# A change to a kernel

A Trainium2 kernel in raw Bass. Each change is traced through the code before it is run; then its result is given, and at the end why.

## The inputs

From the reference program:

~~~python
D_MODEL = 1024
BATCH = 1
SEQ = 256
DEPTH = 2
CONV_WIDTH = D_MODEL // 2
CONV_GROUPS = 8
CONV_KERNEL = 31
N_HEADS = 8
HEAD_DIM = 64
N_KV_HEADS = 2
GQA = N_HEADS // N_KV_HEADS
ATTN_WIDTH = N_HEADS * HEAD_DIM
KV_WIDTH = N_KV_HEADS * HEAD_DIM
MIX_WIDTH = CONV_WIDTH + ATTN_WIDTH
N_BRANCH = 3
IN_WIDTH = 2 * CONV_WIDTH + ATTN_WIDTH + 6 * KV_WIDTH + N_HEADS * N_BRANCH
CMP_BLOCK = 32
CMP_STRIDE = 16
CMP_HIDDEN = 256
SEL_BLOCK = 64
SEL_TOPK = 8
WINDOW = 512
Q_BLOCK = 128
FORCE_BONUS = 1e4
NEG_INF = -1e30
D_FF = 2816
N_EXPERTS = 8
TOP_K = 2
D_FF_EXPERT = 3584
N_DENSE = (DEPTH + 1) // 2
N_MOE = DEPTH // 2
EPS = 1e-6
kernel_name = "hymba_conformer_nsa_moe_block"
_drawn_inputs = setup_inputs
def setup_inputs(seed: int = 0) -> dict:
    key = jax.random.key(seed)
    ks = jax.random.split(key, 32)
    def nrm(k, shape, scale):
        return jax.random.normal(k, shape, jnp.float32) * scale
    L, Dh = DEPTH, HEAD_DIM
    return {
        "x": nrm(ks[0], (BATCH, SEQ, D_MODEL), 1.0),
        "attn_norm_g": 1.0 + nrm(ks[1], (L, D_MODEL), 0.02),
        "w_in": nrm(ks[2], (L, D_MODEL, IN_WIDTH), D_MODEL ** -0.5),
        "conv_dw_w": nrm(ks[3], (L, CONV_KERNEL, CONV_WIDTH), CONV_KERNEL ** -0.5),
        "conv_dw_b": nrm(ks[4], (L, CONV_WIDTH), 0.02),
        "conv_ln_g": 1.0 + nrm(ks[5], (L, CONV_WIDTH), 0.02),
        "conv_ln_b": nrm(ks[6], (L, CONV_WIDTH), 0.02),
        "q_norm_g": 1.0 + nrm(ks[7], (L, Dh), 0.02),
        "k_norm_g": 1.0 + nrm(ks[8], (L, N_BRANCH, Dh), 0.02),
        "cmp_pos_k": nrm(ks[9], (L, CMP_BLOCK, Dh), 0.1),
        "cmp_pos_v": nrm(ks[10], (L, CMP_BLOCK, Dh), 0.1),
        "cmp_k_w1": nrm(ks[11], (L, CMP_BLOCK * Dh, CMP_HIDDEN), (CMP_BLOCK * Dh) ** -0.5),
        "cmp_k_b1": nrm(ks[12], (L, CMP_HIDDEN), 0.02),
        "cmp_k_w2": nrm(ks[13], (L, CMP_HIDDEN, Dh), CMP_HIDDEN ** -0.5),
        "cmp_k_b2": nrm(ks[14], (L, Dh), 0.02),
        "cmp_v_w1": nrm(ks[15], (L, CMP_BLOCK * Dh, CMP_HIDDEN), (CMP_BLOCK * Dh) ** -0.5),
        "cmp_v_b1": nrm(ks[16], (L, CMP_HIDDEN), 0.02),
        "cmp_v_w2": nrm(ks[17], (L, CMP_HIDDEN, Dh), CMP_HIDDEN ** -0.5),
        "cmp_v_b2": nrm(ks[18], (L, Dh), 0.02),
        "w_out": nrm(ks[19], (L, MIX_WIDTH, D_MODEL), MIX_WIDTH ** -0.5),
        "ffn_norm_g": 1.0 + nrm(ks[20], (L, D_MODEL), 0.02),
        "dense_w1": nrm(ks[21], (N_DENSE, D_MODEL, D_FF), D_MODEL ** -0.5),
        "dense_w3": nrm(ks[22], (N_DENSE, D_MODEL, D_FF), D_MODEL ** -0.5),
        "dense_w2": nrm(ks[23], (N_DENSE, D_FF, D_MODEL), D_FF ** -0.5),
        "router_w": nrm(ks[24], (N_MOE, D_MODEL, N_EXPERTS), D_MODEL ** -0.5),
        "moe_w1": nrm(ks[25], (N_MOE, N_EXPERTS, D_MODEL, D_FF_EXPERT), D_MODEL ** -0.5),
        "moe_w3": nrm(ks[26], (N_MOE, N_EXPERTS, D_MODEL, D_FF_EXPERT), D_MODEL ** -0.5),
        "moe_w2": nrm(ks[27], (N_MOE, N_EXPERTS, D_FF_EXPERT, D_MODEL), D_FF_EXPERT ** -0.5),
    }
def setup_inputs(seed=0):
    import zlib
    import numpy as np
    out = dict(_drawn_inputs(seed))
    spreads = {}
    factors = {'q_norm_g': 2.689,
     'k_norm_g': 4.149,
     'cmp_pos_k': 3.113,
     'cmp_k_b1': 8.0,
     'cmp_k_b2': 6.557,
     'cmp_v_b1': 2.822,
     'cmp_v_b2': 3.737}
    for name, (base, spread) in spreads.items():
        noise = np.random.default_rng([zlib.crc32(name.encode()), seed]).standard_normal(out[name].shape)
        drawn = base * np.exp(spread * noise) if base else spread * noise
        out[name] = __import__('jax').numpy.asarray(drawn.astype(out[name].dtype))
    for name, factor in factors.items():
        out[name] = (out[name] * factor).astype(out[name].dtype)
    return out
~~~

## The kernel

This version passes the check below. Parts that the changes do not touch are left out, as marked.

~~~python
from contextlib import ExitStack
import concourse.bass as bass
from concourse import mybir
P = 128
BANK = 512
ALU = mybir.AluOpType
ACT = mybir.ActivationFunctionType
F32 = mybir.dt.float32
F32R = mybir.dt.float32r
I32 = mybir.dt.int32
AX_X = mybir.AxisListType.X
NEG = -1e30
EPS = 1e-6
def hymba_trunk(nc, x, w_in, cmp_k_w1, cmp_v_w1, w_out, dense_w1, dense_w3, dense_w2,
                moe_w1, moe_w3, moe_w2, small, rows, router, out):
    S, D = x.shape
    L = w_in.shape[0]
    CONV = w_out.shape[1] // 2
    HD, KV, G = 64, 2, 4
# ... lines 20 to 24 left out
    MC = CPAD + NCMP
    HID = cmp_k_w1.shape[2]
    FD = dense_w1.shape[1]
# ... lines 28 to 33 stand in the diff
    ZA = w_in.shape[2] - 2 * CONV
    AW = H * HD
    KC0, VC0, KS0, VS0, KW0, VW0, GL0 = [AW + i * KV * HD for i in range(7)]
# ... lines 37 to 39 left out
    assert NT == 2 and NH == 2 and S <= 512 and FE % BANK == 0 and FD % P == 0 and L == 2
    sizes = [("attn_g", KD), ("ffn_g", KD), ("conv_w", CC * TAPS), ("conv_b", CC), ("ln_g", CC), ("ln_b", CC),
# ... lines 42 to 53 left out
    for l in range(L):
# ... lines 55 to 75 left out
    CHUNK = tuple(sum(SUBS[:c]) for c in range(BLOCKS))
# ... lines 77 to 103 left out
        return ((0, 1),) if lanes is SHARED else tuple((n,) for n in range(len(lanes)))
# ... lines 105 to 171 left out
    with ctx:
        def sb(name, shape, dt=F32):
            return ctx.enter_context(nc.sbuf_tensor(name, shape, dt))
        def sem(name):
            return ctx.enter_context(nc.semaphore(name))
# ... lines 177 to 183 left out
        x_sb = sb("x_sb", [P, NT, D])
        hn = sb("hn", [P, NT, D])
# ... lines 186 to 189 left out
        ident = sb("ident", [P, P])
        before = sb("before", [P, P])
        ones = sb("ones", [P, P])
# ... lines 193 to 200 left out
        rms = sb("rms", [P, 2])
# ... lines 202 to 211 left out
        tie = sb("tie", [P, E])
# ... lines 213 to 287 left out
        h_rows = sb_e("h_rows", [P, NT, D])
# ... lines 289 to 295 left out
        key, rank, room, extra = sb_e("key", [P, E]), sb_e("rank", [P, E]), sb_e("room", [P, E]), sb_e("extra", [P, E])
# ... lines 297 to 303 left out
        bank = [ctx.enter_context(nc.psum_tensor(f"bank{b}", [P, BANK], F32)) for b in range(8)]
# ... lines 305 to 311 left out
        ss_ready, ms_ready, rms_ready, hn_ready = sem("ss_ready"), sem("ms_ready"), sem("rms_ready"), sem("hn_ready")
        hT_psum, hT_ready = sem("hT_psum"), sem("hT_ready")
# ... lines 314 to 338 left out
        wo_psum, x_ready = sem("wo_psum"), sem("x_ready")
        w_hi_ready, w_lo_ready, w_used = sem("w_hi_ready"), sem("w_lo_ready"), sem("w_used")
        hTs_hi, hTs_ready = sem("hTs_hi"), sem("hTs_ready")
# ... lines 342 to 349 stand in the diff
        sg_ready, act_ready = sem("sg_ready"), sem("act_ready")
        actT_psum, actT_ready = sem("actT_psum"), sem("actT_ready")
        sel_ready, own_psum, own_ready = sem("sel_ready"), sem("own_psum"), sem("own_ready")
# ... lines 353 to 361 left out
        def source(kind, l, c):
            if kind == "win":
                n = min(BANK, w_in.shape[2] - c * BANK)
                return w_in[l, :, c * BANK:c * BANK + n].rearrange("(k p) n -> p k n", p=P), KD, n
# ... lines 366 to 368 left out
            if kind == "wout":
                return w_out[l, :, c * BANK:(c + 1) * BANK].rearrange("(k p) n -> p k n", p=P), KD, BANK
# ... lines 371 to 437 left out
        def wait_part(eng, j, key):
# ... lines 439 to 459 left out
        ZDUP_BANK, HID_BANK, KC_BANK, CS_BANK = (6, 7), 2, 6, 7
# ... lines 461 to 463 left out
        PT_BANK = ((0, 7), (4, 5), (4, 6), (5, 6), (5, 6), (0, 7))
        WO_BANK = ((4, 3), (2, 5))
# ... lines 466 to 472 stand in the diff
            for i in range(NT):
                sp.dma_start(x_sb[:, i, :], x[i * P:(i + 1) * P, :]).then_inc(x_loaded[i], 16)
            tenant = {}
            for key in stream:
                if key in slot_of:
                    n = slot_of[key]
                    parts, dst, arrived = (2 * (n % SLOTS), 2 * (n % SLOTS) + 1), slot(n), slot_arrived[n % SLOTS]
                else:
                    t = piece_of[key]
                    parts, dst, arrived = (place(t),), raw(t), piece_arrived[t % RAW]
                for before_it in dict.fromkeys(tenant[q] for q in parts if q in tenant):
                    sp.wait_ge(*last_read(before_it))
                tenant.update({q: key for q in parts})
                src, k, m = source(*key)
                dst = dst[:, 0:k * m].rearrange("p (k n) -> p k n", k=k)
                if key in halved:
                    sp.dma_start(dst[:, :, 0:S], src[:, :, 0:S]).then_inc(glu_arrived[0], 16)
                    if key[2] == 1:
                        for c in range(2):
                            sp.dma_start(view("win", key[1], c)[:, :, S:BANK],
                                         source("win", key[1], c)[0][:, :, S:BANK]).then_inc(glu_arrived[1], 16)
                else:
                    sp.dma_start(dst, src).then_inc(arrived, 16)
# ... lines 496 to 498 left out
            def fetch(w, s, lanes, kind, c, at):
                w1, w3, w2 = w
                if kind == "e2" and split_end(lanes, c) and at >= 2 * SUBS[c] - 2:
                    f = CHUNK[c] * FB + 2 * (2 * SUBS[c] - 2)
                    h, k, n = ((0, 0, 4), (1, 0, 2), (1, 2, 2))[at - (2 * SUBS[c] - 2)]
                    src = w2[f * P:(f + 4) * P, h * BANK:(h + 1) * BANK].rearrange("(p k) n -> p k n", k=4)[:, k:k + n, :]
                    dst = part(s)[:, 0:n * BANK].rearrange("p (k n) -> p k n", k=n)
                elif kind == "e2":
                    f = CHUNK[c] * FB + 2 * at
                    src = w2[f * P:(f + 2) * P, :].rearrange("(p k) n -> p k n", k=2)
                    dst = part(s).rearrange("p (k n) -> p k n", k=2)
                else:
                    n = SUBS[c] * BANK
                    src = (w1 if kind == "e1" else w3)[:, at, CHUNK[c] * BANK:CHUNK[c] * BANK + n]
                    dst = part(s)[:, 0:n]
                sp.dma_start(dst, src).then_inc(part_arrived[s], 16)
            for t in range(TURNS):
                w = {}
                for m, (kind, c, half, who) in enumerate(FETCH[t], PARTS[0][t]):
                    s, _, after = PLACE[m]
                    if after is not None:
                        sp.wait_ge(w_used, BASE + after)
                    elif s in tenant:
                        sp.wait_ge(*last_read(tenant[s]))
                    elif s < 2 * SLOTS + 2 * SPLIT:
                        sp.wait_ge(o_psum, NT * L)
# ... lines 525 to 531 stand in the diff
                        else:
                            sp.wait_ge(order_ready, 1)
                            r = RANKS[t][who]
                            w[who] = weights(sp.value_load(order_i[0:1, r:r + 1], min_val=0, max_val=E - 1))
                    fetch(w[who], s, LANES[t], kind, c, half)
            sp.wait_ge(trips_ready, 1)
            more = sp.value_load(trips_i[0:1, 0:1], min_val=0, max_val=1)
            with sp.If(more > 0):
                freed = [last_uses(WHOLE)[key] for key in FETCH_AGAIN]
                sp.wait_ge(w_used, BASE + USES[0][TURNS])
                with sp.Fori(0, E) as j:
                    w = weights(j)
                    for m, (kind, c, half, _) in enumerate(FETCH_AGAIN):
                        if m >= RING_AGAIN:
                            sp.wait_ge(w_used, nth(j, USES, BASE + freed[m - RING_AGAIN]))
                        else:
                            last = m + RING_AGAIN * (FILLED_AGAIN[m] - 1)
                            sp.wait_ge(w_used, nth(j, USES, BASE + freed[last] - USES[1]))
                        fetch(w, m % RING_AGAIN, WHOLE, kind, c, half)
                sp.wait_ge(added, FOUR[0][TURNS] + E * FOUR[1])
            for q in range(NT * NH):
                n, i = divmod(q, NT)
                sp.wait_ge(added, FOUR[0][TURNS - 1] + q + 1)
                sp.dma_start(out[i * P:(i + 1) * P, n * BANK:(n + 1) * BANK],
                             x_sb[:, i, n * BANK:(n + 1) * BANK]).then_inc(stored, 16)
            sp.wait_ge(stored, 16 * NT * NH)
        @block.gpsimd
        def _(pl):
            nc.gpsimd.memset(ident[:], 0.0).then_inc(const_step, 1)
            nc.gpsimd.memset(ones[:], 1.0).then_inc(const_step, 1)
# ... lines 562 to 575 left out
            pl.wait_ge(const_step, 12)
            nc.gpsimd.memset(tie[:, 0:1], float(16 * S * E)).then_inc(tie_ready, 1)
# ... lines 578 to 587 left out
            for n, p0 in enumerate((0, HD)):
                pl.wait_ge(const_ready, 5 + n)
                blk = group_mean[p0:p0 + HD, HD - p0:2 * HD - p0]
                nc.gpsimd.memset(blk, 0.0).then_inc(const_ready, 1)
            pl.wait_ge(const_ready, 7)
# ... lines 593 to 595 left out
            for l in range(L):
                def norm(m):
                    for i in range(NT):
                        pl.wait_ge(ms_ready, NT * m + i + 1)
                        nc.gpsimd.tensor_tensor(rms[:, i:i + 1], ss[:, i:i + 1], minus_half[:, 0:1],
                                                ALU.pow).then_inc(rms_ready, 1)
                def squares(h):
                    pl.wait_ge(centred_ready, 2 * l + h + 1)
                    part = slice(2 * h, 2 * h + 2)
                    nc.gpsimd.tensor_tensor(u[:, part, PAD:], y[:, part, :], y[:, part, :],
                                            ALU.mult).then_inc(squares_ready, 1)
                def deviations(h):
                    pl.wait_ge(var_ready, 2 * l + h + 1)
                    c = slice(LN0 + 8 * h, LN0 + 8 * h + 8)
                    nc.gpsimd.tensor_tensor(rstat[:, c], stat[:, c], minus_half[:, 0:8], ALU.pow).then_inc(rvar_ready, 1)
                def qk_deviations(i):
                    pl.wait_ge(stat_ready, NT * l + i + 1)
                    nc.gpsimd.tensor_tensor(rstat[:, 12 * i:12 * i + 12], stat[:, 12 * i:12 * i + 12],
                                            minus_half[:, 0:12], ALU.pow).then_inc(rstat_ready, 1)
                def compressed_deviations():
                    pl.wait_ge(cstat_ready, l + 1)
                    nc.gpsimd.tensor_tensor(cstat[0:MC, 1:2], cstat[0:MC, 0:1], minus_half[0:MC, 0:1],
                                            ALU.pow).then_inc(rcstat_ready, 1)
                def weighted(n, kv):
                    i, b, h0, nh = units[n]
                    keys = (i + 1) * P
                    pl.wait_ge(scale_ready, kv_count(l, n, kv))
                    p3 = probs[n][:, kv, :].rearrange("p (h k) -> p h k", h=nh)
                    nc.gpsimd.tensor_tensor(p3, p3, pscale[:, n, kv, 0:nh].unsqueeze(2).to_broadcast([P, nh, keys]),
                                            ALU.mult).then_inc(p_ready, 1)
# ... lines 626 to 640 left out
                weighted(4, 1)
                weighted(5, 0)
                weighted(5, 1)
# ... lines 644 to 650 stand in the diff
        @block.scalar
        def _(sc):
            sc.dma_start(par[:], small.rearrange("l p n -> p l n")).then_inc(par_loaded, 16)
# ... lines 654 to 657 left out
            def square_sum(m, i, n):
                if m == 0:
                    sc.wait_ge(x_loaded[i], 16)
                else:
                    sc.wait_ge(x_ready, 4 * (m - 1) + NH * i + n + 1)
                part = slice(n * BANK, (n + 1) * BANK)
                nc.scalar.activation(hn[:, i, part], x_sb[:, i, part], ACT.Square, scale=D ** -0.5,
                                     accum_out=half_ms[:, i, n:n + 1]).then_inc(ss_ready, 1)
            def square_sums(m):
                for i in range(NT):
                    for n in range(NH):
                        square_sum(m, i, n)
            def high_part(t):
# ... lines 671 to 673 left out
                nc.scalar.copy(split_part(0, t), raw(t)).then_inc(w_hi_ready, 1)
            sc.wait_ge(const_ready, 7)
            nc.scalar.copy(ident_r[:], ident[:]).then_inc(mask_ready, 1)
            nc.scalar.copy(causal_r[:], causal[:]).then_inc(mask_ready, 1)
            for l in range(L):
                square_sums(2 * l)
                if l == 0:
# ... lines 681 to 683 left out
                    sc.wait_ge(act_step, L)
                def evacuate_z(c, i):
                    w = min(BANK, ZA - c * BANK)
                    sc.wait_ge(z_psum, 6 * l + Z_COUNT[c][i])
                    nc.scalar.copy(z[:, i, c * BANK:c * BANK + w], bank[Z_BANK[c][i]][:, 0:w]).then_inc(z_ready, 1)
                def z_high(c, part):
# ... lines 690 to 694 left out
                    nc.scalar.copy(z_hi[part], view("win", l, 2 + c)[:, 4 * part:4 * part + 4, :]).then_inc(z_hi_ready, 1)
# ... lines 696 to 701 left out
                def doubled(i):
                    sc.wait_ge(z_ready, 6 * l + Z_COUNT[1][i])
                    src = z[:, i, KC0:KC0 + 4 * HD].rearrange("p (a d) -> p a d", a=4)
                    nc.scalar.copy(zdup[:, i], src.unsqueeze(2).to_broadcast([P, 4, 2, HD])).then_inc(zdup_ready, 1)
# ... lines 706 to 709 left out
                def finished_q(i):
                    sc.wait_ge(qkT_psum, 4 * l + Q_TURN[i])
                    nc.scalar.activation(qT[:, :, i * P:(i + 1) * P], bank[Q_BANK[i]][:].rearrange("p (g t) -> p g t", g=G),
                                         ACT.Copy, scale=q_gain[:, l:l + 1]).then_inc(qkT_ready, 1)
                def finished_k(i):
                    sc.wait_ge(qkT_psum, 4 * l + K_TURN[i])
                    for b in range(2):
                        nc.scalar.activation(kT[:, b, i * P:(i + 1) * P], bank[K_BANK[i]][:, b * P:(b + 1) * P],
                                             ACT.Copy, scale=p_(l, "k_g", 1 + b)).then_inc(qkT_ready, 1)
# ... lines 719 to 734 left out
                def evacuate_cpT(i):
                    sc.wait_ge(cpT_psum, NT * l + i + 1)
                    nc.scalar.copy(cpT[0:2 * CPAD, i, :], bank[CPT_BANK[i]][0:2 * CPAD, :]).then_inc(cpT_ready, 1)
                def evacuate_pT(n, kv):
                    i, b, h0, nh = units[n]
                    sc.wait_ge(pT_psum, kv_count(l, n, kv))
                    src = bank[PT_BANK[n][kv]][:]
                    if i == 0:
                        nc.scalar.copy(probsT_early[:, kv, b, :], src).then_inc(pT_ready, 1)
                    else:
                        nc.scalar.copy(probsT[:, kv, b, :, h0 * P:(h0 + nh) * P],
                                       src.rearrange("p (k n) -> p k n", k=2)).then_inc(pT_ready, 1)
# ... lines 747 to 754 left out
                def attention_high(i, h):
                    sc.wait_ge(hT_ready, 4 * (2 * l) + 2 * i + h + 1)
                    part = (slice(None), slice(4 * h, 4 * h + 4), slice(i * P, (i + 1) * P))
                    nc.scalar.copy(aT_hi[part], hT[part]).then_inc(aT_hi_ready, 1)
# ... lines 759 to 854 left out
                if l == 0:
                    for g in range(NDG + 1):
                        if g >= 1:
# ... lines 858 to 860 left out
                            nc.scalar.copy(dact_hi[:, (g - 1) % 2].rearrange("p a t -> p (a t)"),
# ... lines 862 to 868 left out
                        if g + 1 < NDG:
                            high_part(piece_of["d1", 0, g + 1])
                            high_part(piece_of["d3", 0, g + 1])
# ... lines 872 to 878 stand in the diff
            def gathered(j, lanes, q):
                sc.wait_ge(xs_psum, nth(j, FOUR, q + 1))
                width = len(lanes) * P
                nc.scalar.copy(xs[:, 2 * q:2 * q + 2, 0:width],
# ... lines 883 to 888 left out
            def turned(j, lanes, c, group):
                for sub in range(SUBS[c]):
                    for n in group:
                        sc.wait_ge(actT_psum, nth(j, STEPS, turn_step(lanes, c, n, sub) + 1))
                        nc.scalar.copy(actT[:, n, sub % 2 * BANK:(sub % 2 + 1) * BANK],
                                       bank[turn_bank(j, c, n, sub)][:]).then_inc(actT_ready, 1)
            def own_slots(j, n):
                sc.wait_ge(own_psum, nth(j, OWN, n + 1))
                b = bank[banks(j, ("e2", 0, 0))[n]]
                nc.scalar.copy(selT[:, n, :], b[:, 0:S]).then_inc(own_ready, 1)
                nc.scalar.copy(slot_weight[:, n:n + 1], b[:, S:S + 1]).then_inc(own_ready, 1)
# ... lines 900 to 915 left out
            sc.wait_ge(trips_ready, 1)
# ... lines 917 to 924 left out
        def _(dv):
            steps = [0]
            def link(ins):
                steps[0] += 1
                ins.then_inc(dve_step, 1)
                dv.wait_ge(dve_step, steps[0])
# ... lines 931 to 935 left out
            def mean_square(m, i):
                dv.wait_ge(ss_ready, NH * (NT * m + i + 1))
                V.tensor_scalar(ss[:, i:i + 1], half_ms[:, i, 0:1], half_ms[:, i, 1:2], EPS, ALU.add,
                                ALU.add).then_inc(ms_ready, 1)
            def scaled_rows(m, i):
                dv.wait_ge(rms_ready, NT * m + i + 1)
                V.tensor_scalar(hn[:, i, :], x_sb[:, i, :], rms[:, i:i + 1], None, ALU.mult).then_inc(hn_ready, 1)
            def normalise(m):
                if m > 0:
                    dv.wait_ge(dense_done, 1)
                    for n in range(NH):
                        add_to_x(2 * n, 0, n).then_inc(x_ready, 1)
                mean_square(m, 0)
                if m > 0:
                    dv.wait_ge(w_used, BASE)
                    for n in range(NH):
                        add_to_x(2 * n + 1, 1, n).then_inc(x_ready, 1)
# ... lines 953 to 960 left out
            def gained(m, i, h=None):
                l, ffn = divmod(m, 2)
                gain = p_(l, "ffn_g" if ffn else "attn_g", 0, KD)
                for h in range(2) if h is None else (h,):
                    q = 2 * i + h
                    dv.wait_ge(hT_psum, 4 * m + q + 1)
                    V.tensor_tensor(hT[:, 4 * h:4 * h + 4, i * P:(i + 1) * P],
                                    bank[TR_BANK[m % 2][q]][:].rearrange("p (k t) -> p k t", k=4),
                                    gain[:, 4 * h:4 * h + 4].unsqueeze(2).to_broadcast([P, 4, P]),
                                    ALU.mult).then_inc(hT_ready, 1)
# ... lines 971 to 978 left out
            def eidx_less():
                V.tensor_scalar(eidx[:], eidx[:], -float(E), None, ALU.add).then_inc(eidx_ready, 1)
            for l in range(L):
                if l == 0:
                    normalise(0)
                def glu(c):
                    dv.wait_ge(sig_ready, CC * l + c + 1)
                    V.tensor_tensor(u[:, c, PAD:], bank[GLU_BANK[c]][:, 0:S], sig[:, c % 2, :], ALU.mult).then_inc(u_ready, 1)
                def conv_taps(c0, taps):
                    if taps[0] == 0:
                        dv.wait_ge(u_ready, CC * l + c0 + 2)
                    for tap in taps:
                        for c in (c0, c0 + 1):
                            w = p_(l, "conv_w", c * TAPS + tap)
                            if tap == 0:
                                V.tensor_scalar(y[:, c, :], u[:, c, 0:S], w, p_(l, "conv_b", c), ALU.mult,
                                                ALU.add).then_inc(conv_step, 1)
                            else:
                                dv.wait_ge(conv_step, conv_n[0] - 1)
                                V.scalar_tensor_tensor(out=y[:, c, :], in0=u[:, c, tap:tap + S], scalar=w,
                                                       in1=y[:, c, :], op0=ALU.mult,
                                                       op1=ALU.add).then_inc(conv_step, 1)
# ... lines 1001 to 1015 left out
                def blocks(a):
                    dv.wait_ge(blk_clear, l + 1)
                    dv.wait_ge(zdup_psum, 2 * l + a + 1)
                    for kv in range(KV):
                        for q in range(2):
                            r = slice(q * HD, (q + 1) * HD)
                            src = bank[ZDUP_BANK[a]][r, kv * S:(kv + 1) * S].rearrange("p (c o e) -> p c o e", e=2, o=8)
                            for half in range(2):
                                dst = blkT[r, a, 8 * half:8 * half + 8, kv * CPAD:kv * CPAD + NCMP]
                                V.tensor_tensor(dst, src[:, half:half + NCMP, :, q].rearrange("p c o -> p o c"),
                                                par[r, l, col["pos"] + a * LP + 8 * half:
                                                    col["pos"] + a * LP + 8 * half + 8].unsqueeze(2)
                                                .to_broadcast([HD, 8, NCMP]), ALU.add).then_inc(blk_ready, 1)
                def square_sums_z(i):
# ... lines 1030 to 1032 left out
                    V.tensor_scalar(stat[:, i * 12:(i + 1) * 12], stat[:, i * 12:(i + 1) * 12], 1.0 / HD, EPS,
                                    ALU.mult, ALU.add).then_inc(stat_ready, 1)
# ... lines 1035 to 1071 left out
                def scaled_probs(n, kv):
# ... lines 1073 to 1079 left out
                    V.tensor_tensor(sc_, sc_, gv, ALU.mult).then_inc(scale_ready, 1)
# ... lines 1081 to 1085 left out
                def variances(h):
                    dv.wait_ge(var_psum, 2 * l + h + 1)
                    V.tensor_scalar(stat[:, LN0 + 8 * h:LN0 + 8 * h + 8], bank[VAR_BANK[h]][:, 0:8], EPS, None,
                                    ALU.add).then_inc(var_ready, 1)
                def group_normed(h):
                    dv.wait_ge(rvar_psum, 2 * l + h + 1)
                    part = y[:, 2 * h:2 * h + 2, :]
                    V.tensor_tensor(part, part, bank[DEV_BANK[h]][:].rearrange("p (c t) -> p c t", c=2),
                                    ALU.mult).then_inc(yn_ready, 1)
# ... lines 1095 to 1103 left out
                def compressed_probs():
# ... lines 1105 to 1115 left out
                    V.tensor_tensor(cflat, cflat, crs[:].unsqueeze(2).to_broadcast([P, NT * H, NCMP]),
                                    ALU.mult).then_inc(cp_ready, 1)
                m = 2 * l + 1
                def projected(i, n):
                    dv.wait_ge(wo_psum, 4 * l + NH * i + n + 1)
                    add_to_x(WO_BANK[i][n], i, n).then_inc(x_ready, 1)
# ... lines 1122 to 1232 left out
                group_normed(1)
                if l == 0:
                    low_part(piece_of["d3", 0, 0])
# ... lines 1236 to 1256 stand in the diff
                            dv.wait_ge(dact_hi_ready, g)
                            V.tensor_tensor(dact_lo[:, (g - 1) % 2].rearrange("p a t -> p (a t)"),
                                            dact[:, (g - 1) % 2, :],
# ... lines 1260 to 1265 left out
                        if g < NDG:
                            dv.wait_ge(dsg_ready, g + 1)
                            dv.wait_ge(w_used, piece_of["d3", 0, g] + 1)
                            V.tensor_tensor(dact[:, g % 2, :], dsg[:, g % 2, :], bank[6 + g % 2][:],
                                            ALU.mult).then_inc(dact_ready, 1)
# ... lines 1271 to 1273 left out
            def r_(a):
                return rt[:, a]
            def bc(v):
# ... lines 1277 to 1283 stand in the diff
                link(V.tensor_tensor(r_(tmp), r_(tmp), eidx[:], ALU.mult))
                link(V.tensor_reduce(idx, r_(tmp), AX_X, ALU.min))
                link(V.tensor_tensor(r_(onehot), eidx[:], bc(idx), ALU.is_equal))
            first_max(logits, rv[:, 0, :], 1, 2, rv[:, 4, :])
            link(V.scalar_tensor_tensor(out=r_(3), in0=r_(1), scalar=-3e38, in1=logits, op0=ALU.mult, op1=ALU.add))
            first_max(r_(3), rv[:, 1, :], 4, 2, rv[:, 5, :])
            V.tensor_tensor(r_(5), r_(1), r_(4), ALU.add).then_inc(chosen_ready, 1)
            V.tensor_tensor(rv[:, 2, :], rv[:, 1, :], rv[:, 0, :], ALU.subtract).then_inc(lse_ready, 1)
            dv.wait_ge(chosen_ready, 1)
# ... lines 1293 to 1302 stand in the diff
            link(V.tensor_tensor(perm[:], rank[:].unsqueeze(1).to_broadcast([P, E, E]),
                                 rank_at[:].unsqueeze(2).to_broadcast([P, E, E]), ALU.is_equal))
# ... lines 1305 to 1310 stand in the diff
                link(V.tensor_reduce(dst, moved[:], AX_X, ALU.add))
            in_order(pos_tab[:, :, 0:E], r_(9))
            def chosen_slots(slots, numbers, column):
# ... lines 1314 to 1333 left out
            dv.wait_ge(lexp_ready, 1)
# ... lines 1335 to 1353 left out
            V.tensor_copy(trips_i[:], mcount[:, 0:1]).then_inc(trips_ready, 1)
            dv.wait_ge(trips_ready, 1)
            def gated(j, lanes, c, n):
                dv.wait_ge(w_used, up_done(j, lanes, "e3", c, n))
                for sub in range(SUBS[c]):
                    dv.wait_ge(sg_ready, nth(j, STEPS, step(lanes, c, n, sub) + 1))
                    cols = slice(sub * BANK, (sub + 1) * BANK)
                    V.tensor_tensor(act[n][:, cols], act[n][:, cols], bank[banks(j, ("e3", c, n))[sub]][:],
                                    ALU.mult).then_inc(act_ready, 1)
            def summing(j, lanes, c, n, halves=range(NH)):
                for h in halves:
# ... lines 1365 to 1370 left out
                    if c == 0:
                        V.tensor_scalar(ye[:, n, cols], b[:], slot_weight[:, n:n + 1], None,
                                        ALU.mult).then_inc(summed, 1)
                    else:
                        dv.wait_ge(summed, nth(j, SUMS, sums(lanes, c - 1, n) + h + 1))
                        V.scalar_tensor_tensor(out=ye[:, n, cols], in0=b[:], scalar=slot_weight[:, n:n + 1],
                                               in1=ye[:, n, cols], op0=ALU.mult, op1=ALU.add).then_inc(summed, 1)
# ... lines 1378 to 1408 left out
        def _(pe):
            T = nc.tensor
            pe.wait_ge(const_ready, 7)
            def keep_busy(b, n):
# ... lines 1413 to 1423 stand in the diff
                    if upper and n == KD // 2:
                        pe.wait_ge(*upper)
                    last = T.matmul(dst, lhs(k), rhs(k), start=(n == 0), stop=(n == len(chunks) - 1))
                return last
            for l in range(L):
                if l > 0:
                    keep_busy(4, 12)
                transpose_rows(2 * l, 0)
                if l > 0:
                    pe.wait_ge(x_ready, 4 * (2 * l - 1) + 1)
                    keep_busy(0, 6)
                transpose_rows(2 * l, 1)
                pe.wait_ge(hT_ready, 4 * (2 * l) + 3)
                def z_product(c, i):
# ... lines 1438 to 1441 left out
                    if c == 2:
                        product(dst, lambda k: hT[:, k, r], lambda k: w[:, k, :], range(KD)).then_inc(z_psum, 1)
# ... lines 1444 to 1507 left out
                def transpose_ck():
                    pe.wait_ge(kcn_ready, l + 1)
                    T.transpose(bank[KC_BANK][:, P:P + MC], kcn[0:MC].rearrange("p e d -> p (e d)"),
                                ident[0:MC, 0:MC]).then_inc(kcT_psum, 1)
# ... lines 1512 to 1598 left out
                A_PART, B_PART, O_PART = (0, 1), (2, 3), tuple(range(CC, KD))
                def project(i, n, chunks):
                    w = view("wout", l, n)
                    for k in chunks:
                        last = T.matmul(bank[WO_BANK[i][n]][:], mixT[:, k, i * P:(i + 1) * P], w[:, k, :],
                                        start=(k == 0), stop=(k == B_PART[-1]))
                    if chunks == B_PART:
                        last.then_inc(wo_psum, 1)
# ... lines 1607 to 1702 left out
                project(0, 1, O_PART)
# ... lines 1704 to 1710 left out
                project(1, 1, A_PART)
# ... lines 1712 to 1717 left out
                pe.wait_ge(mix_ready, NT * l + 2)
                project(1, 0, O_PART)
                pe.wait_ge(conv_mix, CC * l + 4)
# ... lines 1721 to 1730 stand in the diff
                                        start=(k == 0), stop=(k == KD - 1))
                    return last
                def token_rows(i):
                    for h in range(2):
                        for k in range(4):
                            last = T.transpose(bank[HBACK_BANK[2 * i + h]][:, k * P:(k + 1) * P],
                                               hT[:, 4 * h + k, i * P:(i + 1) * P], ident[:])
# ... lines 1738 to 1753 stand in the diff
                    pe.wait_ge(hTs_ready, 3)
                    def up(kind, g):
                        t = piece_of[kind, 0, g]
# ... lines 1757 to 1759 left out
                        hi, lo = split_views(t, KD)
                        for f in range(2):
                            dst = bank[(4 if kind == "d1" else 6) + g % 2][:, f * S:(f + 1) * S]
                            c = slice(f * P, (f + 1) * P)
                            for k in range(KD):
                                if k == KD // 2:
# ... lines 1766 to 1768 left out
                                last = T.matmul(dst, lo[:, k, c], hT_hi[:, k, :], start=False, stop=(k == KD - 1))
                        last.then_inc(w_used, 1)
                    def down(g):
# ... lines 1772 to 1775 left out
                        order = [(f, n, i) for f in range(2) for n in range(NH) for i in range(NT)]
                        if g == NDG - 1:
                            order.sort(key=lambda o: o[2])
                        for f, n, i in order:
# ... lines 1780 to 1785 left out
                            if end and (n, i) == (NH - 1, 0):
                                last.then_inc(dense_done, 1)
                        last.then_inc(w_used, 1)
                    for g in range(NDG):
                        up("d1", g)
                        up("d3", g)
# ... lines 1792 to 1802 stand in the diff
                width = len(lanes) * P
                for k in range(2):
                    kk = 2 * q + k
                    for i in range(NT):
                        last = T.matmul(bank[gather_banks(j)[(q + 2) % 4]][:, k * S:k * S + width], h_rows[:, i, kk * P:(kk + 1) * P],
# ... lines 1808 to 1900 left out
            def own_slots(j, lanes, n, columns, scattering):
                b = banks(j, ("e2", 0, 0))[n]
                pe.wait_ge(trips_ready, 1)
# ... lines 1904 to 1925 left out
            def turn(j, lanes, columns, previous=None, following=None):
                scattering = previous is not None
                for c in range(BLOCKS):
# ... lines 1929 to 1942 left out
                    for group in together(lanes):
                        for sub in range(SUBS[c]):
                            for n in group:
                                transposes(j, lanes, c, n, sub, following is not None)
# ... lines 1947 to 1953 stand in the diff
                gather(0, LANES[0], q)
            for t in range(TURNS):
                turn(t, LANES[t], RANKS[t], LANES[t - 1] if t > 0 else None, LANES[t + 1] if t + 1 < TURNS else None)
            scatter(TURNS - 1, LANES[TURNS - 1], (1,))
            pe.wait_ge(trips_ready, 1)
# ... lines 1959 to 1967 left out
def kernel(**inputs):
# ... lines 1969 to 1973 left out
    B, S, D = a["x"].shape
    L, P = a["w_in"].shape[0], 128
    HD, KV, G = 64, 2, 4
# ... lines 1977 to 2011 left out
~~~

## The check

Each version is built for the chip and then run in the instruction-level simulator with its race detector on. The run must end, and the outputs must be finite and agree with the reference within bounds. A version can fail by a data race, a semaphore race, a deadlock, NaN or inf, wrong values, a read of memory that it has not written, or a refusal by the build. The simulator fills memory that was never written with NaN and refuses most reads of bytes that still belong to an earlier tile. The race detector takes semaphore waits and drains, with what follows from them, as order. Queue order serves between TensorE's matmuls and transposes, except in the row-tile case below; on another engine it does not order a compute instruction's write after an earlier compute instruction's read, whatever the distance. It also counts as data races, when nothing orders them, two engines on one PSUM bank and 32-partition quadrant, reads included; two matmuls from different row tiles of one tiling mode into one bank and quadrant; and two Pool instructions in which different Q7 cores both read or both write the same 16 partitions, the cores being counted from each operand's start partition. A wait on an engine's compute instruction covers its earlier compute instructions. Most reads of SBUF or PSUM bytes last written under another tensor's name are refused, padding included.

## Change 1, to the kernel above

~~~diff
--- before.py
+++ after.py
@@ -28,6 +28,7 @@
     E, FE = moe_w1.shape[0], moe_w1.shape[2]
     NT = S // P
     KD = D // P
+    FILL = (5, 24)
     NH = D // BANK
     CC = CONV // P
     LP = CMP_BLOCK * HD // P
@@ -342,8 +343,8 @@
         dsg_ready, dact_ready, dact_hi_ready, dact_lo_ready = (
             sem("dsg_ready"), sem("dact_ready"), sem("dact_hi_ready"), sem("dact_lo_ready"))
         dve_step, act_step = sem("dve_step"), sem("act_step")
-        logit_psum, lse_ready, lexp_ready, chosen_ready, pos_psum, trips_ready, eidx_ready, tie_ready = (
-            sem("logit_psum"), sem("lse_ready"), sem("lexp_ready"), sem("chosen_ready"), sem("pos_psum"),
+        logit_psum, lse_ready, lexp_ready, chosen_ready, count_psum, pos_psum, trips_ready, eidx_ready, tie_ready = (
+            sem("logit_psum"), sem("lse_ready"), sem("lexp_ready"), sem("chosen_ready"), sem("count_psum"), sem("pos_psum"),
             sem("trips_ready"), sem("eidx_ready"), sem("tie_ready"))
         order_ready, iota_ready = sem("order_ready"), sem("iota_ready")
         hback_psum, h_ready = sem("hback_psum"), sem("h_ready")
@@ -466,7 +467,7 @@
         TR_BANK = ((4, 5, 6, 7), (0, 6, 7, 1))
         LN0 = 24
         SIDES = ((0, 1, 2, 3), (4, 5, 6, 7))
-        HBACK_BANK, POS_BANK, COUNT0 = (3, 4, 6, 5), 1, 32
+        HBACK_BANK, POS_BANK, COUNT_BANK = (3, 4, 6, 5), 1, 7
         block = ctx.enter_context(nc.Block())
         @block.sync
         def _(sp):
@@ -525,7 +526,7 @@
                     elif s < RING + ONCE - 1:
                         sp.wait_ge(*last_read(("wout", L - 1, NH - 1)))
                     else:
-                        sp.wait_ge(hT_psum, 8 * L)
+                        sp.wait_ge(ss_ready, 2 * L * NT * NH)
                     if who not in w:
                         if RANKS[t][who] == 0:
                             w[who] = weights(0)
@@ -644,7 +645,7 @@
                 squares(1)
                 deviations(1)
                 norm(2 * l + 1)
-            pl.wait_ge(hn_ready, NT * (2 * L - 1) + 1)
+            pl.wait_ge(x_ready, 4 * (2 * L - 1))
             for at, base, n in ((0, HALF, QUARTER), (QUARTER, 0, HALF)):
                 nc.gpsimd.iota(iota_x[:, at:at + n], pattern=[[1, n]], base=base, channel_multiplier=0,
                                allow_small_or_imprecise_dtypes=True).then_inc(iota_ready, 1)
@@ -872,7 +873,9 @@
             for q in range(4):
                 i, h = divmod(q, 2)
                 sc.wait_ge(hback_psum, q + 1)
-                nc.scalar.copy(h_rows[:, i, h * BANK:(h + 1) * BANK], bank[HBACK_BANK[q]][:]).then_inc(h_ready, 1)
+                sc.wait_ge(rms_ready, NT * (2 * L - 1) + i + 1)
+                nc.scalar.activation(h_rows[:, i, h * BANK:(h + 1) * BANK], bank[HBACK_BANK[q]][:], ACT.Copy,
+                                     scale=rms[:, i:i + 1]).then_inc(h_ready, 1)
             sc.wait_ge(lse_ready, 1)
             nc.scalar.activation(rv[:, 3, :], rv[:, 2, :], ACT.Exp).then_inc(lexp_ready, 1)
             nc.scalar.activation(cstat[:, 1:2], ones[:, 0:1], ACT.Silu)
@@ -1236,21 +1239,25 @@
                 projected(0, 0)
                 projected(0, 1)
                 mean_square(m, 0)
-                scaled_rows(m, 0)
-                projected(1, 0)
-                gained(m, 0, 0)
-                projected(1, 1)
-                gained(m, 0, 1)
-                mean_square(m, 1)
                 if l == 0:
+                    scaled_rows(m, 0)
+                    projected(1, 0)
+                    gained(m, 0, 0)
+                    projected(1, 1)
+                    gained(m, 0, 1)
+                    mean_square(m, 1)
                     split_low(0, 0)
-                scaled_rows(m, 1)
-                if l == 0:
+                    scaled_rows(m, 1)
                     split_low(0, 1)
-                gained(m, 1)
-                if l == 0:
+                    gained(m, 1)
                     split_low(1, 0)
                     split_low(1, 1)
+                else:
+                    gained(m, 0)
+                    projected(1, 0)
+                    projected(1, 1)
+                    gained(m, 1)
+                    mean_square(m, 1)
                 if l == 0:
                     for g in range(NDG + 1):
                         if g >= 1:
@@ -1277,7 +1284,9 @@
                 return v.unsqueeze(2).to_broadcast([P, NT, E])
             dv.wait_ge(eidx_ready, 1)
             dv.wait_ge(logit_psum, 1)
-            logits = bank[0][:, 0:NT * E].rearrange("p (i e) -> p i e", i=NT)
+            dv.wait_ge(rms_ready, NT * 2 * L)
+            logits = r_(10)
+            link(V.tensor_tensor(logits, bank[0][:, 0:NT * E].rearrange("p (i e) -> p i e", i=NT), bc(rms[:]), ALU.mult))
             def first_max(src, top, onehot, tmp, idx):
                 link(V.tensor_reduce(top, src, AX_X, ALU.max))
                 link(V.tensor_tensor(r_(tmp), src, bc(top), ALU.is_equal))
@@ -1293,10 +1302,9 @@
             link(V.tensor_scalar(r_(8), r_(5), float(4 * S), -float(4 * S), ALU.mult, ALU.add))
             dv.wait_ge(tie_ready, 1)
             dv.wait_ge(iota_ready, 2)
-            dv.wait_ge(pos_psum, 1)
-            link(V.scalar_tensor_tensor(out=key[:], in0=bank[POS_BANK][:, COUNT0:COUNT0 + E], scalar=float(E), in1=tie[:],
+            dv.wait_ge(count_psum, 1)
+            link(V.scalar_tensor_tensor(out=key[:], in0=bank[COUNT_BANK][:, 0:E], scalar=float(E), in1=tie[:],
                                         op0=ALU.mult, op1=ALU.add))
-            V.tensor_tensor(r_(9), r_(8), bank[POS_BANK][:, 0:NT * E].rearrange("p (i e) -> p i e", i=NT), ALU.add)
             link(V.tensor_tensor(above[:], key[:].unsqueeze(1).to_broadcast([P, E, E]),
                                  key[:].unsqueeze(2).to_broadcast([P, E, E]), ALU.is_gt))
             link(V.tensor_reduce(rank[:], above[:], AX_X, ALU.add))
@@ -1305,6 +1313,8 @@
             link(V.tensor_tensor(above[:], perm[:], rank_at[:].unsqueeze(1).to_broadcast([P, E, E]), ALU.mult))
             link(V.tensor_reduce(order_f[:], above[:], AX_X, ALU.add))
             V.tensor_copy(order_i[:], order_f[:]).then_inc(order_ready, 1)
+            dv.wait_ge(pos_psum, 1)
+            link(V.tensor_tensor(r_(9), r_(8), bank[POS_BANK][:, 0:NT * E].rearrange("p (i e) -> p i e", i=NT), ALU.add))
             def in_order(dst, src):
                 for i in range(NT):
                     link(V.tensor_tensor(moved[:, i], perm[:], src[:, i].unsqueeze(1).to_broadcast([P, E, E]), ALU.mult))
@@ -1413,11 +1423,16 @@
                 for _ in range(n):
                     T.transpose(bank[b][:, 0:P], ident[:], ident[:])
             def transpose_rows(m, i, h=None):
-                pe.wait_ge(hn_ready, NT * m + i + 1)
+                last_norm = m == 2 * L - 1
+                if not last_norm:
+                    pe.wait_ge(hn_ready, NT * m + i + 1)
+                src = x_sb if last_norm else hn
                 for h in range(2) if h is None else (h,):
+                    if last_norm:
+                        pe.wait_ge(x_ready, 4 * (m - 1) + NH * i + h + 1)
                     for k in range(4):
                         last = T.transpose(bank[TR_BANK[m % 2][2 * i + h]][:, k * P:(k + 1) * P],
-                                           hn[:, i, (4 * h + k) * P:(4 * h + k + 1) * P], ident[:])
+                                           src[:, i, (4 * h + k) * P:(4 * h + k + 1) * P], ident[:])
                     last.then_inc(hT_psum, 1)
             def product(dst, lhs, rhs, chunks, upper=None):
                 for n, k in enumerate(chunks):
@@ -1721,10 +1736,15 @@
                 project(0, 0, B_PART)
                 project(0, 1, B_PART)
                 project(1, 1, O_PART)
-                project(1, 0, B_PART)
-                transpose_rows(2 * l + 1, 0, 0)
-                project(1, 1, B_PART)
-                transpose_rows(2 * l + 1, 0, 1)
+                if l == 0:
+                    project(1, 0, B_PART)
+                    transpose_rows(2 * l + 1, 0, 0)
+                    project(1, 1, B_PART)
+                    transpose_rows(2 * l + 1, 0, 1)
+                else:
+                    transpose_rows(2 * l + 1, 0)
+                    project(1, 0, B_PART)
+                    project(1, 1, B_PART)
                 def route(i, chunks):
                     for k in chunks:
                         last = T.matmul(bank[0][:, i * E:(i + 1) * E], hT[:, k, i * P:(i + 1) * P], router_sb[:, k, :],
@@ -1738,16 +1758,18 @@
                         last.then_inc(hback_psum, 1)
                 if l == 0:
                     keep_busy(3, 24)
+                    transpose_rows(2 * l + 1, 1)
                 else:
+                    transpose_rows(2 * l + 1, 1, 0)
                     pe.wait_ge(hT_ready, 4 * (2 * l + 1) + 2)
-                    route(0, range(KD))
-                transpose_rows(2 * l + 1, 1)
-                if l == 1:
-                    token_rows(0)
+                    route(0, range(4))
+                    transpose_rows(2 * l + 1, 1, 1)
+                    route(0, range(4, KD))
                     pe.wait_ge(hT_ready, 4 * (2 * l + 1) + 3)
                     route(1, range(4))
                     pe.wait_ge(hT_ready, 4 * (2 * l + 2))
                     route(1, range(4, KD)).then_inc(logit_psum, 1)
+                    token_rows(0)
                     token_rows(1)
                 if l == 0:
                     keep_busy(3, 20)
@@ -1792,11 +1814,12 @@
                         if g >= 1:
                             down(g - 1)
                     down(NDG - 1)
-            keep_busy(2, 5)
+            keep_busy(2, FILL[0])
             pe.wait_ge(chosen_ready, 1)
             chosen = rt[:, 5]
-            T.matmul(bank[POS_BANK][:, COUNT0:COUNT0 + E], ones[:], chosen[:, 0, :], start=True, stop=False)
-            T.matmul(bank[POS_BANK][:, COUNT0:COUNT0 + E], ones[:], chosen[:, 1, :], start=False, stop=True)
+            T.matmul(bank[COUNT_BANK][:, 0:E], ones[:], chosen[:, 0, :], start=True, stop=False)
+            T.matmul(bank[COUNT_BANK][:, 0:E], ones[:], chosen[:, 1, :], start=False, stop=True) \
+                .then_inc(count_psum, 1)
             T.matmul(bank[POS_BANK][:, 0:NT * E], before[:], chosen.rearrange("p i e -> p (i e)"), start=True, stop=False)
             T.matmul(bank[POS_BANK][:, E:2 * E], ones[:], chosen[:, 0, :], start=False, stop=True).then_inc(pos_psum, 1)
             def gather(j, lanes, q):
@@ -1947,7 +1970,7 @@
                             if sub > 0:
                                 down(j, lanes, c, group, sub - 1, following is not None)
                         down(j, lanes, c, group, SUBS[c] - 1, following is not None)
-            keep_busy(2, 3)
+            keep_busy(2, FILL[1])
             pe.wait_ge(sel_ready, SELECTS[0][1])
             pe.wait_ge(h_ready, 4)
             for q in range(4):
~~~

### Trace

1. Hunks in order.
- H1: `FILL = (5, 24)`.
- H2: new semaphore `count_psum`.
- H3: `COUNT0` replaced by `COUNT_BANK = 7`.
- H4: SP's last-branch fetch waits `ss_ready >= 16` instead of `hT_psum >= 16`.
- H5: the Pool iota into `iota_x` waits `x_ready >= 12` instead of `hn_ready >= 7`.
- H6: ScalarE evacuates `HBACK_BANK` into `h_rows` with `scale=rms[:, i:i+1]`, after `rms_ready >= 6+i+1`.
- H7: new DVE order for l=1 (m=3); `scaled_rows(3, *)` removed.
- H8: logits become `r_(10)` = bank 0 × `rms`, after `rms_ready >= 8`.
- H9, H10: `key` is read from bank 7 after `count_psum`; the `r_(9)` add moves later, behind `pos_psum`, now linked.
- H11: `transpose_rows(3, …)` reads `x_sb` and waits on `x_ready`.
- H12, H13: PE order for l=1 changes; `route(0)` is split around a transpose; `token_rows(0)` moves later.
- H14: count matmuls go to bank 7 and increment `count_psum`.
- H15: the second `keep_busy` count goes from 3 to 24.

2. Arithmetic. Before, hT = (x·rms)ᵀ·gain. Now hT = xᵀ·gain. `rms` is one value per token, and tokens are on partitions both in bank 0 (`hT[:, k, i*P:(i+1)*P]` is the stationary operand) and in the back-transposed rows. Scaling after is equivalent. The experts read `h_rows` in `gather`. Other readers of hT at m=3 are not printed.

3. Counts at m=3. `x_ready`: m=1 gives 1–4, m=2 gives 5–8, m=3 gives 9–12 in the order (0,0), (0,1), (1,0), (1,1). The H11 wait is `8 + 2i + h + 1` = 9, 10, 11, 12, which matches. `hT_psum` 13–16 come in the order q=0..3, and `gained` waits `12+q+1`. `rms_ready` totals 8, with 7 for i=0 and 8 for i=1, as H6 and H8 ask. `ss_ready` totals 4·2·2 = 16.

4. Cycle test at l=1. PE runs `project(0,0,B)` (`wo_psum` 5) and `project(0,1,B)` (6), then transposes q=0,1 needing `x_ready` 9 and 10, which DVE gives after `wo_psum` 5 and 6. DVE `mean_square(3,0)` needs `ss_ready >= 14`, which ScalarE gives after `x_ready` 10. `gained(3,0)` needs `hT_psum` 13, 14. PE then gives `wo_psum` 7, 8, DVE gives `x_ready` 11, 12, PE transposes q=2,3, and `gained(3,1)` follows. `mean_square(3,1)` gives `ms_ready` 8 and Pool gives `rms_ready` 8. Pool's `x_ready >= 12` comes after that norm. No cycle appears.

5. PSUM banks at l=1. `TR_BANK[1] = (0, 6, 7, 1)`; `WO_BANK` uses 4, 3, 2, 5, so the two sets are disjoint. The q=1 transpose into bank 6 moves ahead of `project(1,0,B)`. It now sits behind `x_ready >= 10`, where it sat behind `hn_ready >= 7`; the last other user of bank 6 is in lines left out. `route(0, range(4))` overwrites bank 0 after `hT_ready >= 14`, which covers `gained`'s read of bank 0 (count 13). The transpose between the two halves of `route(0)` writes bank 1, so bank 0's bits are untouched. `route(1)` with `start=True` clears bank 0's bits after group 0 has ended; by the Trainium skill, "PSUM — Partial Sum Buffer", that clears bits and leaves data.

6. `token_rows` writes banks 3, 4, 6, 5 after PE waited `hT_ready >= 16`. That increment follows every `projected` read (4, 3, 2, 5) and `gained`'s read of bank 6 on DVE, so the wait covers them. `keep_busy(2, …)` is behind the same wait, and the longer count changes only time.

7. Bank 7 for counts. Its last printed access is `gained` q=2 (`hT_ready` 15), covered by the wait for 16. The pair is `start=True` then `start=False` over columns 0:8. DVE reads after `count_psum >= 1`; PE's next two matmuls write bank 1, a different bank. Can a later PE write to bank 7 meet the `key` read? Gathers are behind `sel_ready`, which `chosen_slots` would give after the linked `key` chain; its body is left out. Bank 1 is read after `pos_psum >= 1`, and the link now orders `r_(9)` before `in_order`.

8. `r_(10)`. The allocation of `rt` is left out. The highest printed index before was 9, so whether slot 10 exists or is otherwise used cannot be seen. If it exists, it is written by the linked product before `first_max` reads it. The instruction has one PSUM input and one SBUF input, both from partition 0, fp32, shape [128, 2, 8], which is legal.

9. H6. The activation reads PSUM with a per-partition scale, a form `finished_q` also uses with `ACT.Copy`. `rms[:, i]` is written by Pool and waited at 7 or 8. Pool's m=3 write of `rms[:, i]` follows `ms_ready`, which follows DVE's `scaled_rows(2, i)` read on that engine. Nothing printed writes `rms` later.

10. H4 and H5 protect regions that are reused. The old waits named the last use of `hn`: PE's transposes (`hT_psum` 16) and `scaled_rows(3,0)` (`hn_ready` 7). The last access to `hn` is now ScalarE's `square_sum`, which writes `hn[:, i, part]` as scratch.
- H4: `ss_ready >= 16` is the last such write, so a DMA into a part over `hn` is ordered after it. Do PE's m=2 reads of `hn` precede it? That write waits `x_ready` 12 ← `wo_psum` 8, which covers earlier PE work.
- H5: the iota follows `norm(3)` on Pool, which waited `ms_ready >= 8` ← `ss_ready >= 16`. It is therefore after all squares. `x_ready >= 12` names `projected(1,1)` ← `wo_psum` 8, all of the `w_out` products, which `ms_ready >= 8` already covers.
- What is lost against the old waits: `hT_psum >= 16` also implied the transposes. Those now read `x_sb` and `ident`, which stay live (`x_sb` is stored to `out`). `hn_ready >= 7` came after `rms_ready` 7 on DVE; the new `ms_ready >= 8` is later in DVE's stream than that position. The aliasing lines themselves are left out.

11. `x_sb` has a new reader on PE. Its next writer is the expert accumulation on DVE, after DVE waited `hT_psum >= 16` in `gained(3,1)`, which closes it. ScalarE's square and PE's transpose both only read it, in SBUF.

12. Removed with `scaled_rows(3, *)`: the waits `rms_ready` 7 and 8 on DVE, restored as 8 in H8, and `hn_ready` 7 and 8. `hn_ready` now ends at 6. Both printed waiters above 6 (Pool, `transpose_rows`) are changed; no other printed line waits on it. `h_rows` is an `sb_e` tensor, written after `hback_psum`, which now fires later than before. `ss[:, 1]` is written at m=3 after Pool's m=2 read, which DVE saw through `rms_ready` 6.

13. Weighing. No printed line shows a fault. The open points are the extent of `rt` for `r_(10)` and the earlier write to bank 6, both in lines left out. The riskiest new access is the weight fetch over the reused region, closed by `sp.wait_ge(ss_ready, 2 * L * NT * NH)`, the last write of `hn`. The forecast is a pass.

Verdict before the run: it passes the check (chance of passing: 70 in 100).

### Result

The version passed the check.

## Why change 1 passed

A near version failed with a data race:

~~~text
PsumBankConflict: PSUM bank conflict (core 0): DVE READ(bank1) and the earlier PE WRITE(bank1) both use PSUM bank 1, partitions 0-31, and nothing orders them: the earlier instruction is PE instruction #2457 and engine DVE is only synchronized with PE instructions through #2455.
Prior Instruction I-7442 :  PE Matmult out=[dt.float32@bank1_set+8:[[512, 128], [1, 8]]] in=[dt.float32@rt_set+80:[[256, 128], [1, 8]], dt.float32@ones_set:[[128, 128], [1, 128]]] start_tensor_calc=False stop_tensor_calc=True tile_size=(128, 128) tile_position=(0, 0)  update:S[pos_psum]++1
[cut]
~~~

From that version to this one:

~~~diff
--- before.py
+++ after.py
@@ -468,5 +468,5 @@
         LN0 = 24
         SIDES = ((0, 1, 2, 3), (4, 5, 6, 7))
-        HBACK_BANK, POS_BANK, COUNT0 = (3, 4, 6, 5), 1, 32
+        HBACK_BANK, POS_BANK, COUNT_BANK = (3, 4, 6, 5), 1, 7
         block = ctx.enter_context(nc.Block())
         @block.sync
@@ -1304,5 +1304,5 @@
             dv.wait_ge(iota_ready, 2)
             dv.wait_ge(count_psum, 1)
-            link(V.scalar_tensor_tensor(out=key[:], in0=bank[POS_BANK][:, COUNT0:COUNT0 + E], scalar=float(E), in1=tie[:],
+            link(V.scalar_tensor_tensor(out=key[:], in0=bank[COUNT_BANK][:, 0:E], scalar=float(E), in1=tie[:],
                                         op0=ALU.mult, op1=ALU.add))
             link(V.tensor_tensor(above[:], key[:].unsqueeze(1).to_broadcast([P, E, E]),
@@ -1818,6 +1818,6 @@
             pe.wait_ge(chosen_ready, 1)
             chosen = rt[:, 5]
-            T.matmul(bank[POS_BANK][:, COUNT0:COUNT0 + E], ones[:], chosen[:, 0, :], start=True, stop=False)
-            T.matmul(bank[POS_BANK][:, COUNT0:COUNT0 + E], ones[:], chosen[:, 1, :], start=False, stop=True) \
+            T.matmul(bank[COUNT_BANK][:, 0:E], ones[:], chosen[:, 0, :], start=True, stop=False)
+            T.matmul(bank[COUNT_BANK][:, 0:E], ones[:], chosen[:, 1, :], start=False, stop=True) \
                 .then_inc(count_psum, 1)
             T.matmul(bank[POS_BANK][:, 0:NT * E], before[:], chosen.rearrange("p i e -> p (i e)"), start=True, stop=False)
~~~

The change reads the expert counts earlier: `key` now waits on `count_psum`, which the second count matmul increments, while TensorE still has the two position matmuls into `bank[POS_BANK]` to run. In the kernel before the change, counts and positions shared bank 1, and `dv.wait_ge(pos_psum, 1)` stood before the `key` read, covering all four matmuls. With that wait moved down, what keeps the read right is `COUNT_BANK = 7`: `key` reads `bank[COUNT_BANK][:, 0:E]`, and the positions in bank 1 are read only after `pos_psum`.

The near version kept the counts at `bank[POS_BANK][:, COUNT0:COUNT0 + E]`. The message names the write: the matmul into bank 1, 8 columns from offset 8, that increments `pos_psum`, PE instruction #2457, while DVE is synchronized only through #2455. That is two instructions earlier, which fits the `count_psum` matmul. The read is likely the `key` instruction, columns 32 to 39, disjoint from the write's 8 to 15.

The rule is in the check, the message and the Trainium skill, "PSUM — Partial Sum Buffer": two engines on one bank and quadrant collide even at different columns, and colliding reads can return wrong data. Neither version was run on a chip.

The trace in hindsight. Step 7 decided it: `key` reads bank 7 after `count_psum`, while "PE's next two matmuls write bank 1, a different bank". One statement in step 10 is false: `hn_ready` 7 did not name the last use of `hn`, since before the change `scaled_rows(3, 1)` and PE's transposes of `hn` came after that increment. The new waits do not rest on it. Steps resting on left-out lines, among others: 2 (other readers of `hT`), 5 (earlier use of bank 6), 7 (the body of `chosen_slots`), 8 (the extent of `rt`), 10 (the aliasing). The message prints `rt` with a row of 256 and `chosen[:, 0, :]` at offset 80, so 16 slots of 16 elements, and `r_(10)` fits. The pass settles the other doubts for the simulator only. Step 13 ranked the weight fetch as riskiest; the near run shows a fault at the `key` read and shows nothing about that fetch.

To carry over. When a PSUM read is moved onto an earlier semaphore, list the matmuls TensorE issues after that increment and check that none writes the same bank and quadrant before a wait covers it; disjoint columns do not separate them.
